# A change to a kernel

A Trainium2 kernel in Tile. Each change is traced through the code before it is run; then its result is given, and at the end why.

## The inputs

From the reference program:

~~~python
D_MODEL = 1024
BATCH = 1
SEQ = 1024
DEPTH = 2
SB_HEADS = 8
SB_HEAD_DIM = 64
SB_WIDTH = SB_HEADS * SB_HEAD_DIM
RET_HEADS = 4
RET_HEAD_DIM = 128
RET_WIDTH = RET_HEADS * RET_HEAD_DIM
EVEN_IN = 3 * SB_WIDTH + 4 * RET_WIDTH
GLA_HEADS = 4
GLA_DK = 128
GLA_DV = 256
GLA_K_WIDTH = GLA_HEADS * GLA_DK
GLA_V_WIDTH = GLA_HEADS * GLA_DV
GLA_GATE_RANK = 16
GLA_GATE_TAU = 16.0
ODD_IN = 2 * GLA_K_WIDTH + 2 * GLA_V_WIDTH + GLA_GATE_RANK
D_FF = 2816
CONV_WIDTH = 3
Q_BLOCK = 128
RET_CHUNK = 128
GLA_CHUNK = 64
ROPE_BASE = 10000.0
EPS = 1e-6
N_EVEN = (DEPTH + 1) // 2
N_ODD = DEPTH // 2
kernel_name = "hybrid_stickbreak_retention_gla_convffn"
_drawn_inputs = setup_inputs
def setup_inputs(seed: int = 0) -> dict:
    key = jax.random.key(seed)
    ks = jax.random.split(key, 20)
    f32 = jnp.float32
    def nrm(k, shape, scale):
        return jax.random.normal(k, shape, f32) * scale
    return {
        'x': nrm(ks[0], (BATCH, SEQ, D_MODEL), 1.0),
        'mix_norm_g': 1.0 + nrm(ks[1], (DEPTH, D_MODEL), 0.02),
        'even_w_in': nrm(ks[2], (N_EVEN, D_MODEL, EVEN_IN), D_MODEL ** -0.5),
        'sb_q_gain': 1.0 + nrm(ks[3], (N_EVEN, SB_HEAD_DIM), 0.02),
        'sb_k_gain': 1.0 + nrm(ks[4], (N_EVEN, SB_HEAD_DIM), 0.02),
        'ret_out_gain': 1.0 + nrm(ks[5], (N_EVEN, RET_HEAD_DIM), 0.02),
        'even_w_out': nrm(ks[6], (N_EVEN, SB_WIDTH + RET_WIDTH, D_MODEL), (SB_WIDTH + RET_WIDTH) ** -0.5),
        'odd_w_in': nrm(ks[7], (N_ODD, D_MODEL, ODD_IN), D_MODEL ** -0.5),
        'gla_w_alpha': nrm(ks[8], (N_ODD, GLA_GATE_RANK, GLA_K_WIDTH), GLA_GATE_RANK ** -0.5),
        'gla_b_alpha': nrm(ks[9], (N_ODD, GLA_K_WIDTH), 0.1),
        'gla_out_gain': 1.0 + nrm(ks[10], (N_ODD, GLA_DV), 0.02),
        'odd_w_out': nrm(ks[11], (N_ODD, GLA_V_WIDTH, D_MODEL), GLA_V_WIDTH ** -0.5),
        'ffn_norm_g': 1.0 + nrm(ks[12], (DEPTH, D_MODEL), 0.02),
        'ffn_w_up': nrm(ks[13], (DEPTH, D_MODEL, 2 * D_FF), D_MODEL ** -0.5),
        'ffn_conv_w': nrm(ks[14], (DEPTH, CONV_WIDTH, D_FF), CONV_WIDTH ** -0.5),
        'ffn_conv_b': nrm(ks[15], (DEPTH, D_FF), 0.01),
        'ffn_w_down': nrm(ks[16], (DEPTH, D_FF, D_MODEL), D_FF ** -0.5),
    }
def setup_inputs(seed=0):
    import zlib
    import numpy as np
    out = dict(_drawn_inputs(seed))
    spreads = {}
    factors = {'sb_q_gain': 8.0,
     'sb_k_gain': 8.0,
     'ret_out_gain': 4.598,
     'gla_b_alpha': 2.909,
     'gla_out_gain': 6.198,
     'ffn_norm_g': 2.784,
     'ffn_conv_b': 7.837}
    for name, (base, spread) in spreads.items():
        noise = np.random.default_rng([zlib.crc32(name.encode()), seed]).standard_normal(out[name].shape)
        drawn = base * np.exp(spread * noise) if base else spread * noise
        out[name] = __import__('jax').numpy.asarray(drawn.astype(out[name].dtype))
    for name, factor in factors.items():
        out[name] = (out[name] * factor).astype(out[name].dtype)
    return out
~~~

## The kernel

This version passes the check below. Parts that the changes do not touch are left out, as marked.

~~~python
import contextlib
import functools
import itertools
import numpy as np
import concourse.bass as bass
import concourse.tile as tile
from concourse import mybir
F32 = mybir.dt.float32
F32R = mybir.dt.float32r
BF16 = mybir.dt.bfloat16
AF = mybir.ActivationFunctionType
ALU = mybir.AluOpType
PSUM = bass.MemoryType.PSUM
P = 128
T = 1024
D = 1024
NC = 8
NF = 22
EPS = 1e-6
HALVES = (slice(0, 512), slice(512, 1024))
class Trunk:
# ... lines 22 to 28 left out
    def pj(self, name, tag="pj"):
        return self.psum.tile([P, 512], F32, tag=tag, name=name, bufs=2)
    def stat(self, name, tag="st"):
        return self.psum.tile([P, 512], F32, tag=tag, name=name, bufs=1)
    def silu(self, x):
        with self.tc.high_priority():
            self.nc.scalar.activation(x, x, AF.Silu)
# ... lines 36 to 39 left out
            raw = self.wp.tile([P, 512], F32, tag="wr", name="wr", bufs=6)[:, :n]
# ... lines 41 to 53 left out
    def unit(self, ps, ops, half, c, last=NC - 1):
        nc = self.nc
        s = HALVES[half]
        per = NC // len(ops)
        hi, lo = ops[c // per]
# ... lines 59 to 62 left out
    def begin(self, gen):
        if gen is not None:
            wait = next(gen, None)
            if wait is not None:
                self.pending.append([wait, gen])
    def tick(self):
        for x in list(self.pending):
            x[0] -= 1
            if x[0] <= 0:
                x[0] = next(x[1], None)
                if x[0] is None:
# ... lines 74 to 77 left out
    def split_parts(self, srcs, ops):
        for raw in [r for src in srcs for r in self.load_weight(src)]:
            ops.append(self.operand(raw, self.split_engine))
            yield
    def work(self, units, then=None):
        for (srcs, body), after in zip(units, [u[0] for u in units[1:]] + [then]):
            ops, parts = self.ahead or ([], None)
            self.split_engine = self.nc.vector
            for _ in parts or self.split_parts(srcs, ops):
                pass
            self.ahead, self.split_engine = None, None
            if after is not None:
# ... lines 90 to 92 left out
            for i, _ in enumerate(body(ops)):
                if i % 3 == 2 and after is not None and len(new) + len(ops) < 6:
# ... lines 95 to 103 left out
    def project(self, src, evac, tag="pj"):
        def body(ops):
            for half in range(2):
                ps = self.pj("pj", tag)
                for c in range(NC):
                    self.unit(ps, ops, half, c)
# ... lines 110 to 121 left out
    def project_tok(self, srcs, evac, tags=()):
        def body(ws):
            for tp in range(4):
                ps = self.pj("pv", tags[tp] if tp < len(tags) else "pj")
# ... lines 126 to 133 left out
    def project_tok_chunks(self, ws, norm):
        pss = [self.psum.tile([P, 512], F32, tag=t, name="pv", bufs=2) for t in ("pj", "pj", "z", "z")]
        for c in range(NC):
            for tb in range(NC):
                self.unit_tok(pss[tb // 2][:, tb % 2 * 256:(tb % 2 + 1) * 256], ws, tb, c, c == 0 and tb % 2 == 0)
                if c == NC - 1 and tb == 4:
                    norm()
        return pss
    def mean(self, name, x, hi, lo):
        nc = self.nc
        nc.scalar.copy(hi, x)
        nc.vector.tensor_tensor(lo, x, hi.bitcast(F32), op=ALU.subtract)
        ps = self.stat(name)
        nc.tensor.matmul(ps, self.ones_r, hi, start=True, stop=False)
        nc.tensor.matmul(ps, self.ones_r, lo, start=False, stop=True)
        return ps
    def rsqrt(self, out, mean, tmp, k=1.0):
        nc = self.nc
        nc.scalar.activation(out, mean, AF.Ln, scale=k, bias=self.eps)
        self.last_exp = nc.scalar.activation(out, out, AF.Exp, scale=-0.5).ins
        nc.vector.scalar_tensor_tensor(tmp, mean, EPS / k, out, op0=ALU.add, op1=ALU.mult)
        nc.vector.scalar_tensor_tensor(tmp, tmp, -0.5 * k, out, op0=ALU.mult, op1=ALU.mult)
        nc.vector.scalar_tensor_tensor(out, tmp, 1.5, out, op0=ALU.add, op1=ALU.mult)
    def norm_begin(self, pool, bufs=1, tags=("ssum0", "ssum1", "nsq")):
        self.np_, self.nbufs, self.stag, self.ntag, self.ntmp = pool, bufs, tags[0], tags[2], None
        self.ssum = [pool.tile([P, 512], F32, tag=t, name="ssum", bufs=bufs if tags[0] == tags[1] else 1)
                     for t in tags[:2]]
        self.first_sq = [True, True]
    def square_sum(self, h, add_on_pool=False, halves=(0, 1)):
        nc = self.nc
        add = (nc.gpsimd if add_on_pool else nc.vector).tensor_tensor
        for i in halves:
            s, ssum = HALVES[i], self.ssum[i]
            if self.first_sq[i]:
                nc.scalar.activation(ssum, h[:, s], AF.Square)
                self.first_sq[i] = False
                continue
            if self.ntmp is None:
                sq = self.np_.tile([P, 512], F32, tag=self.ntag, name="nsq", bufs=self.nbufs)
            else:
                sq = self.ntmp[0]
                self.ntmp = self.ntmp[1:] + [sq]
            nc.scalar.activation(sq, h[:, s], AF.Square)
            add(ssum, ssum, sq, op=ALU.add)
    def norm_chunk(self, c, h):
        nc = self.nc
        if c == 0:
            self.xhi, self.xlo = [], []
        g = self.gains[:, c:c + 1]
        hi, lo = [self.xs.tile([P, T], F32R, tag="xs", name=n, bufs=16) for n in ("xhi", "xlo")]
        for s in HALVES if c == 0 else (slice(0, T),):
            nc.scalar.activation(hi[:, s], h[:, s], AF.Copy, scale=g)
            nc.vector.scalar_tensor_tensor(lo[:, s], h[:, s], g, hi[:, s].bitcast(F32), op0=ALU.mult, op1=ALU.subtract)
        self.xhi.append(hi)
        self.xlo.append(lo)
    def norm_end(self, tok):
        nc = self.nc
        self.rstd = self.cp.tile([P, T], F32, tag="rstd", name="rstd", bufs=1)
        for s, ssum, tag in zip(HALVES, self.ssum, ("st", "O")):
            ps = self.stat("pn", tag)
            if tok:
                nc.tensor.matmul(ps, self.ones_d, ssum, start=True, stop=True)
            else:
                hi = self.np_.tile([P, 512], F32R, tag="glo", name="shi", bufs=3)
                lo = self.np_.tile([P, 512], F32R, tag="ghi" if self.ntag == self.stag else "glo", name="slo", bufs=3)
                nc.scalar.copy(hi, ssum)
                nc.vector.tensor_tensor(lo, ssum, hi.bitcast(F32), op=ALU.subtract)
                nc.tensor.matmul(ps, self.ones_r, hi, start=True, stop=False)
                nc.tensor.matmul(ps, self.ones_r, lo, start=False, stop=True)
            tmp = self.np_.tile([P, 512], F32, tag=self.ntag, name="ntmp", bufs=self.nbufs)
            self.rsqrt(self.rstd[:, s], ps, tmp)
        if tok:
            ps = self.stat("pt")
            for tb in range(NC):
                nc.tensor.matmul(ps[:, tb:tb + 1], self.ssum[tb // 4][:, tb % 4 * P:(tb % 4 + 1) * P],
                                 self.ones_d[:, 0:1], start=True, stop=True)
            self.rstd_tok = self.cp.tile([P, NC], F32, tag="rstdt", name="rstdt", bufs=1)
            tmp = self.np_.tile([P, NC], F32, tag="ntmpt", name="ntmpt", bufs=1)
            self.rsqrt(self.rstd_tok, ps[:, :NC], tmp)
    def out_left(self, wsrc, d, get, engine, early):
        nc = self.nc
        raw = {}
        def load(k):
            unit, o = {"11": (d, 0), "12": (d, 512), "21": (d + 4, 0), "22": (d + 4, 512)}[k]
            raw[k] = get(k) if k in ("21", "22") else self.wp.tile([P, 512], F32, tag="wr", name="wr", bufs=6)
            nc.sync.dma_start(raw[k], wsrc[unit][:, o:o + 512])
        def operand(k):
            return self.operand(raw[k], engine)
        def add(o, a, b, op=ALU.subtract):
            nc.gpsimd.tensor_tensor(raw[o], raw[a], raw[b], op=op)
        def sums():
            load("21")
            load("22")
            raw["s2"] = get("s2")
            add("21", "11", "21")
            add("s2", "22", "21")
        load("11")
        if early:
            sums()
            yield
        yield operand("11")
        load("12")
        if early:
            add("11", "s2", "11", ALU.add)
            yield
        yield operand("12")
        if not early:
            sums()
        yield operand("s2")
        yield operand("21")
        if not early:
            add("11", "s2", "11", ALU.add)
        yield operand("11")
        yield operand("22")
        add("12", "12", "s2")
        yield operand("12")
    def out_lefts(self, wsrc, ds, n, engine=None, early=False):
        def get(i):
            def f(k):
                if i == 0 and k != "s2" and engine is None and not early:
                    return self.wp.tile([P, 512], F32, tag="wr", name="wr", bufs=6)
# ... lines 255 to 257 left out
        ops = [self.out_left(wsrc, d, get(i), engine, early) for i, d in enumerate(ds)]
        made = [[], []]
        for _ in range(n):
            for i in range(2):
                made[i].append(next(ops[i]))
        return [itertools.chain(m, o) for m, o in zip(made, ops)]
    def out_sum(self, cat, k, c, engine):
        i, j = c, c + 4
        t1, t2 = HALVES
        x, y, w, z = cat[i][:, t1], cat[i][:, t2], cat[j][:, t1], cat[j][:, t2]
# ... lines 268 to 272 left out
    def out_hi(self, cat, k, c):
        i, j = c, c + 4
        b = cat[i if k in (1, 5, 7) else j][:, HALVES[k in (3, 5, 6)]]
# ... lines 276 to 278 left out
    def out_lo(self, cat, k, c, engine):
        i, j = c, c + 4
        b = cat[i if k in (1, 5, 7) else j][:, HALVES[k in (3, 5, 6)]]
# ... lines 282 to 291 left out
    def out_first(self, cat, res, norm, mm, gate):
        nc, tc = self.nc, self.tc
        self.xs.release()
        self.big = [None, tc.alloc_tile_pool(name="big1", bufs=1, side="right", reuse_waits="tile")]
        self.right = [{} for _ in range(4)]
        self.slot = {(c, k): o + c for k, o in ((7, 0), (5, 4), (4, 8), (1, 12), (2, 16), (3, 20), (6, 24))
                     for c in range(4)}
# ... lines 299 to 308 left out
        with tc.manual_schedule(engines=self.MANUAL):
# ... lines 310 to 328 left out
            gate(0, 0)
            silu = gate(1, 0)
            L(3, 0, v)
            sm(6, 0, v)
            gate(0, 1)
            self.after = silu, gate(1, 1)
# ... lines 335 to 345 left out
    def out_group(self, ds, ops, h, res, part, cs=range(4)):
        nc = self.nc
        t1, t2 = HALVES
        banks = {}
        begin = {}
        def product(bank, k):
            lefts = [next(o) for o in ops]
            start = (bank, 0) not in banks
            if start:
                for p in range(2):
                    banks[bank, p] = self.pj("out", {"x": "z", "y": "T", "z": "pj"}[bank])
            order = [(p, c) for c in cs for p in range(2)] if part and k == 1 else \
                [(p, c) for p in range(2) for c in cs]
            for p, c in order:
                ps = banks[bank, p]
                (hi, lo), (bh, bl) = lefts[p], self.right[c][k]
                w = slice(c * P, (c + 1) * P)
                nc.tensor.matmul(ps, hi[:, w], bh, start=(start and c == cs[0]), stop=False, skip_group_check=True)
                nc.tensor.matmul(ps, hi[:, w], bl, start=False, stop=False, skip_group_check=True)
                nc.tensor.matmul(ps, lo[:, w], bh, start=False, stop=(c == cs[-1]), skip_group_check=True)
        def sums(block, bank, end):
            for p, d in enumerate(ds):
                d, s = d + (4 if block[0] == "2" else 0), HALVES[block[1] == "2"]
# ... lines 369 to 375 left out
        product("x", 1)
# ... lines 377 to 379 left out
        product("y", 2)
        if not part:
            sums("11", "y", True)
        product("x", 6)
        sums("21", "x", False)
        yield
        product("z", 7)
# ... lines 387 to 390 left out
        product("x", 5)
        sums("22", "x", True)
        product("z", 4)
        sums("21", "z", True)
        product("x", 3)
        sums("12", "x", True)
    def sb_qk(self, pool, begin=None):
# ... lines 398 to 401 left out
        def split(st, s, ts, key):
            gain = self.cols[:, key:key + 1]
            for hd in range(2):
                own = rows[hd]
                nc.scalar.activation(ts[hd][own, s], st[own], AF.Copy, scale=gain[own])
            for hd in range(2):
# ... lines 408 to 410 left out
                nc.vector.scalar_tensor_tensor(low, st[own], gain[own], t.bitcast(F32), op0=ALU.mult, op1=ALU.subtract)
# ... lines 412 to 414 left out
        def evac(tp, ps):
# ... lines 416 to 421 left out
            for j in range(2):
                js = slice(j * 256, (j + 1) * 256)
                nc.scalar.activation(e[1][:, js], ps[:, js], AF.Square, scale=rt[:, j:j + 1])
# ... lines 425 to 444 left out
            s = HALVES[tp // 2]
            yield 2
            for i, ts in enumerate((q, k)):
                st = self.stat("st")
                for j in range(4):
                    o = j % 2 * 256 + i * P
                    nc.tensor.transpose(st[:, j * P:(j + 1) * P], es[tp - 1 + j // 2][:, o:o + P], self.ident)
                split(st, s, ts, i)
                yield 3
        return q, k, evac
    def sb_attend(self, q, k, v, vc, cat, pool):
        nc = self.nc
        old, ob = [None, None], [None]
        def front(qb, hd, b, e, end):
# ... lines 459 to 469 left out
            nc.scalar.activation(rest, z, AF.Sigmoid, scale=-1.0)
            self.last_sig = nc.scalar.activation(w, z, AF.Sigmoid).ins
            if e == end:
                first = 1.0
            else:
                first = r[:, n:n + 1]
                nc.vector.tensor_copy(first, old[hd][:, 0:1])
            nc.vector.tensor_tensor_scan(rest[:, ::-1], rest[:, ::-1], self.zeros[:, :n], first,
# ... lines 478 to 484 left out
            tp = self.psum.tile([P, 512], F32, tag="T", name="T", bufs=2)
# ... lines 486 to 491 left out
        def out(wt, qb, hd, b, e, end):
            n = e - b
            if qb % 4 == 0 and hd == 0 and e == end:
                ob[0] = self.psum.tile([P, 512], F32, tag="O", name="O", bufs=1)
# ... lines 496 to 516 left out
    def ret_rope(self, src, pool):
        nc = self.nc
        rot = self.lp.tile([P, T], F32, tag="L", name="rot", bufs=10)
        def evac(half, ps):
            s = HALVES[half]
# ... lines 522 to 528 left out
    def ret_attend(self, h, q, k, v, vc, cat, pool, com):
# ... lines 530 to 534 left out
        for s in HALVES:
            tp = self.psum.tile([P, 512], F32, tag="T", name="kzT", bufs=2)
# ... lines 537 to 539 left out
            nc.scalar.activation(kz[:, s], tp, AF.Copy, scale=zeta)
            yield 1
        state = None
        for half, s in enumerate(HALVES):
            sc = self.psum.tile([P, 512], F32, tag="T", name="sc", bufs=2)
# ... lines 545 to 547 left out
            st = pool.tile([P, 512], F32, tag="st", name="st", bufs=2)
            nc.vector.scalar_tensor_tensor(
                st.rearrange("p (a b) -> p a b", b=P), sc.rearrange("p (a b) -> p a b", b=P), dcol,
                self.causal.unsqueeze(1).broadcast_to([P, 4, P]), op0=ALU.mult, op1=ALU.mult)
            yield 1
            ob = self.psum.tile([P, 512], F32, tag="O", name="ro", bufs=1)
            for j in range(4):
# ... lines 555 to 558 left out
                nc.tensor.matmul(ob[:, js], vn, st[:, js], start=True, stop=(n == 0))
# ... lines 560 to 578 left out
            nc.scalar.activation(o, ob, AF.Copy, scale=self.cols[:, 2:3])
            def norm(s=s, sq=sq, o=o, last=(h == 3 and half == 1)):
# ... lines 581 to 586 left out
                ps = self.stat("rs")
# ... lines 588 to 596 left out
                nc.scalar.activation(e, e, AF.Exp, scale=-0.5)
# ... lines 598 to 610 left out
    def gate_products(self):
        ps = [self.pj("pj") for _ in range(2)]
        ops, parts = self.ahead
        for _ in parts:
            pass
        def mms():
            for c in (0, *range(NC - 1, 0, -1)):
                for half in range(2):
                    self.unit(ps[half], ops, half, c, last=1)
# ... lines 620 to 622 left out
    def gate(self, cat, res, pool, ps, mm):
        nc, norm = self.nc, self.last_norm
        self.lefts = self.out_lefts(self.a["wo_e"], (0, 1), 2)
        u = [None, None]
        def evac(half, step):
            s = HALVES[half]
            if step == 0:
                t = pool.tile([P, 512], F32, tag="e0", name="e0", bufs=2)
                nc.vector.tensor_tensor(t, ps[half], self.rstd[:, s], op=ALU.mult)
                u[half] = t
                i = nc.scalar.activation(t, t, AF.Silu)
                if half == 1:
                    with self.tc.issue_after(i.ins):
                        nc.scalar.preload_act_table_set("natural_log_exp_and_others")
                return i.ins
            else:
                return nc.vector.tensor_tensor(cat[7][:, s], cat[7][:, s], u[half], op=ALU.mult).ins
        return self.out_first(cat, res, norm, mm, evac)
# ... lines 641 to 645 left out
        neg = self.wp.tile([P, 512], F32, tag="wr", name="neg", bufs=6)[:, :P]
# ... lines 647 to 651 left out
    def even_mixer(self, pss, res):
# ... lines 653 to 655 left out
        def values(com, u, tags=()):
            v = com.tile([P, NC, 256], F32, tag="v", name="v", bufs=2)
            def evac(tp, ps):
                for tb in (2 * tp, 2 * tp + 1):
                    nc.scalar.activation(v[:, tb, :], ps[:, tb % 2 * 256:(tb % 2 + 1) * 256], AF.Copy,
                                         scale=self.rstd_tok[:, tb:tb + 1])
            return v, self.project_tok([a["we_v"][u, 0], a["we_v"][u, 1]], evac, tags)
        with tc.tile_pool(name="lp", bufs=1, reuse_waits="tile") as self.lp, \
                tc.tile_pool(name="com", bufs=1, reuse_waits="tile") as com:
            self.mixer_constants(com)
            with tc.tile_pool(name="sb", bufs=1, reuse_waits="tile") as pool:
# ... lines 667 to 677 left out
                def raw_gate(h):
                    def evac(half, ps):
                        c = cat[4 + h][:, HALVES[half]]
                        nc.vector.tensor_tensor(c, ps, self.rstd[:, HALVES[half]], op=ALU.mult)
# ... lines 682 to 698 left out
                nc.gpsimd.tensor_tensor(self.cos, self.cos, self.rstd, op=ALU.mult)
                nc.gpsimd.tensor_tensor(self.sin, self.sin, self.rstd, op=ALU.mult)
# ... lines 701 to 721 left out
            with tc.tile_pool(name="ret", bufs=1, reuse_waits="tile") as pool:
# ... lines 723 to 746 left out
                group = self.gate(cat, res, com, ps, mm)
        return cat, group
    def gla_block(self, d, half, h):
        c, g = d % 4, self.gains[:, 2 * NC + d:2 * NC + d + 1]
        s = HALVES[half]
# ... lines 752 to 758 left out
    def direct(self, c, k, x, g):
        nc = self.nc
        hi, lo = self.right[c][k] = self.op(self.slot[c, k])
        nc.scalar.activation(hi, x, AF.Copy, scale=g)
# ... lines 763 to 769 left out
    def gla_mixed(self, cs, h, keep=()):
        nc = self.nc
        t1, t2 = HALVES
        t = {}
        for i, c in enumerate(cs):
            ga, gb = [self.gains[:, 2 * NC + d:2 * NC + d + 1] for d in (c, c + 4)]
            x, y, z = h[c][:, t1], keep[i] if keep else h[c][:, t2], h[c + 4][:, t2]
            t[c] = x, y, z
            nc.vector.tensor_scalar(x, x, ga, None, op0=ALU.mult)
            nc.vector.scalar_tensor_tensor(y, h[c][:, t2], ga, x, op0=ALU.mult, op1=ALU.subtract)
# ... lines 780 to 789 left out
        for c in cs:
            z, w = t[c][2], h[c + 4][:, t1]
# ... lines 792 to 799 left out
    def project_pair(self, u, v, fin, pool, s2, ahead=False):
        nc = self.nc
        ops = self.up_operands(self.pair_raw(u, v), s2)
        if ahead:
            ops = iter(list(ops))
        banks = {}
        def product(bank, k):
            hi, lo = next(ops)
            start = bank not in banks
            if start:
                banks[bank] = self.psum.tile([P, 512], F32, tag="T" if bank == "z" else "pj", name="pp", bufs=2)
            ps = banks[bank]
            for c in range(4):
                bh, bl = self.right[c][k]
                w = slice(c * P, (c + 1) * P)
                nc.tensor.matmul(ps, hi[:, w], bh, start=(start and c == 0), stop=False, skip_group_check=True)
                nc.tensor.matmul(ps, hi[:, w], bl, start=False, stop=False, skip_group_check=True)
                nc.tensor.matmul(ps, lo[:, w], bh, start=False, stop=(c == 3), skip_group_check=True)
            return ps
# ... lines 819 to 821 left out
        p, p2, p7 = [pool.tile([P, 512], F32, tag=t, name=t, bufs=1) for t in ("p", "p2", "p7")]
        nc.scalar.copy(p, product("x", 1))
        yield
        fin("11", add(product("y", 2), p))
        yield
        nc.scalar.copy(p2, product("x", 6))
        yield
        nc.scalar.copy(p7, product("z", 7))
        yield
        fin("22", add(product("x", 5), p7))
        yield
        fin("21", add(product("z", 4), p2))
        yield
        fin("12", product("x", 3))
# ... lines 836 to 843 left out
        return self.up_operands(raw, self.wp.tile([P, 512], F32, tag="wr", name="ws", bufs=6))
    def gla_values(self, s, ops, vt):
        nc = self.nc
        banks = {}
        def product(bank, k):
            hi, lo = next(ops)
            start = bank not in banks
            if start:
                tag = {"x": "pj", "y": "z", "z": "T"}[bank]
                banks[bank] = [self.psum.tile([P, 512], F32, tag=tag, name="pv", bufs=2) for _ in range(2)]
            for i in range(4):
                ps = banks[bank][i // 2][:, (i % 2) * 256:(i % 2 + 1) * 256]
                t = slice(i * P, (i + 1) * P)
                for j in range(2):
                    bh, bl = self.right[2 * s + j][k]
                    w = slice(j * 256, (j + 1) * 256)
                    nc.tensor.matmul(ps, bh[:, t], hi[:, w], start=(start and j == 0 and i % 2 == 0), stop=False,
                                     skip_group_check=True)
                    nc.tensor.matmul(ps, bl[:, t], hi[:, w], start=False, stop=False, skip_group_check=True)
                    nc.tensor.matmul(ps, bh[:, t], lo[:, w], start=False, stop=(j == 1), skip_group_check=True)
        def out(bank, t, cols, first=False):
            for i in range(4):
# ... lines 866 to 868 left out
                if first and s == 0:
# ... lines 870 to 872 left out
        product("x", 1)
        out("x", 0, 0, True)
        yield
        product("y", 2)
        out("y", 0, 0)
        yield
        product("x", 6)
        out("x", 0, 1, True)
        yield
        product("z", 7)
        out("z", 1, 1, True)
        yield
        product("x", 5)
        out("x", 1, 1)
        yield
        product("z", 4)
        out("z", 0, 1)
        yield
        product("x", 3)
        out("x", 1, 0, True)
    def gla_decay(self, h, ga, pool, fac):
        nc = self.nc
        bias = self.cols[:, 8 + h:9 + h]
        eq, ek = [self.ap.tile([P, T], F32, tag="ac", name=n, bufs=8) for n in ("eq", "ek")]
        for s in HALVES:
            ps = self.stat("al", ("st", "O")[s.start > 0])
            nc.tensor.matmul(ps, self.walpha[:, h * P:(h + 1) * P], ga[:, s], start=True, stop=True)
            l, sp = eq[:, s], ek[:, s]
            nc.scalar.activation(l, ps, AF.Abs, bias=bias)
            nc.vector.tensor_scalar(sp, ps, bias, 0.0, op0=ALU.add, op1=ALU.min)
            nc.scalar.activation(l, l, AF.Exp, scale=-1.0)
            nc.scalar.activation(l, l, AF.Ln, bias=1.0)
# ... lines 905 to 909 left out
        nc.scalar.activation(fac[:, :7], fac[:, :7], AF.Exp, scale=-1.0 / 16)
        mid = pool.tile([P, NC], F32, tag="mid", name="mid", bufs=2)
        nc.vector.tensor_copy(mid, sp3[:, :, 63])
        nc.vector.tensor_tensor(sp3, sp3, mid.unsqueeze(2).broadcast_to([P, NC, P]), op=ALU.subtract)
        nc.scalar.activation(eq, ek, AF.Exp, scale=-1.0 / 16)
        nc.scalar.activation(ek, ek, AF.Exp, scale=1.0 / 16)
        nc.vector.tensor_tensor(eq, eq, self.rstd, op=ALU.mult)
        nc.gpsimd.tensor_tensor(ek, ek, self.rstd2, op=ALU.mult)
        return eq, ek
    def gla_qk(self, h, eq, ek, pool, s2):
        nc = self.nc
        def fin(block, x):
            s = HALVES[block in ("12", "22")]
# ... lines 923 to 928 left out
    def gla_gates(self, h, o, pool, s2, later=None):
        nc = self.nc
        def fin(block, x):
            s = HALVES[block in ("12", "22")]
            c = o[block[0] == "2"]
            t = pool.tile([P, 512], F32, tag="p", name="p", bufs=1) if block == "12" else x
            nc.vector.tensor_tensor(t, x, self.rstd[:, s], op=ALU.mult)
            nc.vector.tensor_tensor(c[:, s], c[:, s], t, op=ALU.mult)
            nc.scalar.activation(t, t, AF.Exp, scale=-1.0)
            nc.scalar.activation(t, t, AF.Ln, bias=1.0)
            nc.scalar.activation(t, t, AF.Exp, scale=-1.0)
            if later is None:
# ... lines 941 to 943 left out
        return self.project_pair(self.a["wod_t"][8 + 2 * h], self.a["wod_t"][9 + 2 * h], fin, pool, s2,
                                 later is not None)
    def gla_attend(self, h, q, k, v, fac, pool):
# ... lines 947 to 950 left out
        for s in HALVES:
# ... lines 952 to 957 left out
        for half, s in enumerate(HALVES):
            sc = self.psum.tile([P, 512], F32, tag="T", name="gsc", bufs=2)
# ... lines 960 to 962 left out
            st = pool.tile([P, 512], F32, tag="st", name="gst", bufs=2)
            nc.vector.tensor_tensor(
                st.rearrange("p (a b) -> p a b", b=P), sc.rearrange("p (a b) -> p a b", b=P),
                self.causal.unsqueeze(1).broadcast_to([P, 4, P]), op=ALU.mult)
            ob = [self.psum.tile([P, 512], F32, tag="z", name="go", bufs=2) for _ in range(2)]
            for j in range(4):
# ... lines 969 to 971 left out
                for eh in range(2):
                    es = slice(eh * P, (eh + 1) * P)
                    nc.tensor.matmul(ob[eh][:, js], v[:, n, vo + eh * P:vo + (eh + 1) * P], st[:, js],
# ... lines 975 to 977 left out
                if n < NC - 1:
                    cb = self.psum.tile([P, 512], F32, tag="O", name="gcb", bufs=1)[:, :256]
# ... lines 980 to 991 left out
            for eh in range(2):
                nc.scalar.activation(cat[eh][:, s], ob[eh], AF.Copy, scale=self.cols[:, 3 + eh:4 + eh])
# ... lines 994 to 1003 left out
    def odd_mixer(self, start, dec, outs, res):
# ... lines 1005 to 1007 left out
        h, first, mixed, keep = start
        def decay_input():
# ... lines 1010 to 1014 left out
            ps = [self.pj("pa") for _ in range(2)]
            t = self.rstd2[:32, :512]
            def add(o, k, first, last):
                for c in range(4):
                    hi, lo = self.right[c][k]
                    c += 4 * (k in (2, 3))
                    nc.tensor.matmul(o[:32], w[:, c * 32:c * 32 + 32], hi, start=(first and c % 4 == 0), stop=False,
# ... lines 1022 to 1030 left out
            for x, s in zip((t, ps[0][:32]), HALVES):
                raw = dp.tile([32, 512], F32, tag="gr", name="gr", bufs=1)
                nc.vector.tensor_tensor(raw, x, self.rstd[:32, s], op=ALU.mult)
# ... lines 1034 to 1039 left out
        for _ in self.gla_values(0, first, v[0]):
# ... lines 1041 to 1045 left out
        self.norm_end(False)
        keep.release()
        self.np_.release()
        ops = self.value_operands(0, 1)
        ops = itertools.chain([next(ops) for _ in range(1)], ops)
# ... lines 1051 to 1068 left out
        nc.vector.tensor_tensor(self.rstd2, self.rstd, self.rstd, op=ALU.mult)
        work = self.gla_values(1, ops, v[0])
# ... lines 1071 to 1089 left out
        p2 = pool("gla2")
        later = []
        for h in range(4):
# ... lines 1093 to 1102 left out
            o = self.gla_attend(h, *e[h], v[h // 2], fac[h], p2)
# ... lines 1104 to 1110 left out
        p2.release()
        self.lg = pool("lg", "right")
# ... lines 1113 to 1120 left out
        old, self.slot = self.right, dict(zip([(c, k) for k in (1, 2, 3, 6, 7, 5, 4) for c in range(4)], free))
# ... lines 1122 to 1125 left out
        def product(right):
            self.right = right
            next(gates)
            self.right = new
# ... lines 1130 to 1132 left out
        product(old)
        self.lefts = self.out_lefts(a["wo_o"], (0, 1), 0, early=True)
        made = [[], []]
        def left():
            for m, o in zip(made, self.lefts):
                m.append(next(o))
        self.h = []
        group = self.out_group((0, 1), [itertools.chain(iter(m), o) for m, o in zip(made, self.lefts)],
                               self.h, res, True, (0, 1, 3, 2))
        with tc.manual_schedule(engines=self.MANUAL):
            for c in range(4):
                tsum(5, c, g)
            product(old)
            product(old)
# ... lines 1147 to 1154 left out
            product(old)
# ... lines 1156 to 1168 left out
            product(old)
            product(old)
# ... lines 1171 to 1179 left out
            product(old)
# ... lines 1181 to 1226 left out
    def ffn_direct(self, c, k, h, gi):
        nc = self.nc
        d, s = {1: (c, HALVES[0]), 2: (c + 4, HALVES[0]), 3: (c + 4, HALVES[1])}[k]
        g = self.gains[:, gi * NC + d:gi * NC + d + 1]
        hi, lo = self.right[c][k] = self.op(self.slot[c, k])
        nc.scalar.activation(hi, h[d][:, s], AF.Copy, scale=g)
        nc.vector.scalar_tensor_tensor(lo, h[d][:, s], g, hi.bitcast(F32), op0=ALU.mult, op1=ALU.subtract)
    def ffn_mixed(self, cs, h, gi, tmp):
        nc = self.nc
        t1, t2 = HALVES
# ... lines 1237 to 1243 left out
        for c in cs:
            ga, gb = [self.gains[:, gi * NC + d:gi * NC + d + 1] for d in (c, c + 4)]
            x, y, z = t[c] = tmp(c)
            v.tensor_scalar(x, h[c][:, t1], ga, None, op0=ALU.mult)
            v.scalar_tensor_tensor(y, h[c][:, t2], ga, x, op0=ALU.mult, op1=ALU.subtract)
            v.scalar_tensor_tensor(z, h[c + 4][:, t2], gb, y, op0=ALU.mult, op1=ALU.subtract)
# ... lines 1250 to 1256 left out
        for c in cs:
            z = t[c][2]
            gb = self.gains[:, gi * NC + c + 4:gi * NC + c + 5]
            v.scalar_tensor_tensor(z, h[c + 4][:, t1], gb, z, op0=ALU.mult, op1=ALU.subtract)
# ... lines 1261 to 1269 left out
                self.nc.sync.dma_start(raw[k], src)
            else:
                raw[k] = self.load_weight(src, 512)[0]
        return raw
    def up_operands(self, raw, s2):
        g = self.nc.gpsimd.tensor_tensor
        a11, a12, a21, a22 = [raw[k] for k in ("11", "12", "21", "22")]
        yield self.operand(a11)
        yield self.operand(a12)
        g(a21, a11, a21, op=ALU.subtract)
        g(s2, a22, a21, op=ALU.subtract)
        yield self.operand(s2)
        yield self.operand(a21)
        g(a11, s2, a11, op=ALU.add)
        yield self.operand(a11)
        yield self.operand(a22)
        g(a12, a12, s2, op=ALU.subtract)
        yield self.operand(a12)
    def ffn_up(self, layer, j, pools, gout, stores, first=None, mid=None, stats=None):
        nc = self.nc
        cw = self.conv[:, j * 4:j * 4 + 4]
        t1, t2 = HALVES
        pool = pools[0]
        u = pool.tile([P, T + 2], F32, tag="u", name="u", bufs=1)
        nc.vector.memset(u[:, 0:2], 0.0)
        if first is None:
            s2 = pool.tile([P, 512], F32, tag="s2", name="s2", bufs=1)
            ops = self.up_operands(self.up_weights(layer, j), s2)
            for store in stores:
                store()
            del stores[:]
        else:
            ops = first
        banks = {}
        def product(bank, k):
            hi, lo = next(ops)
            start = bank not in banks
            if start:
                banks[bank] = self.pj("up", ("z", "T")[self.nup % 2])
                self.nup += 1
            ps = banks[bank]
            for c in range(4):
                bh, bl = self.right[c][k]
                w = slice(c * P, (c + 1) * P)
                nc.tensor.matmul(ps, hi[:, w], bh, start=(start and c == 0), stop=False, skip_group_check=True)
                nc.tensor.matmul(ps, hi[:, w], bl, start=False, stop=False, skip_group_check=True)
                nc.tensor.matmul(ps, lo[:, w], bh, start=False, stop=(c == 3), skip_group_check=True)
            return ps
        def ev(out, x, y, op=ALU.add):
            nc.vector.tensor_tensor(out, x, y, op=op)
        p = pool.tile([P, 512], F32, tag="p", name="p", bufs=1)
        x = product("x", 1)
# ... lines 1322 to 1346 stand in the diff
        o = sum(self.GROUPS[:g])
        return [(m, 2 * (o + m)) for m in range(self.GROUPS[g])]
    def load_a(self, g, k, m):
        if g >= len(self.GROUPS) or m >= self.GROUPS[g]:
            return
        j = self.pairs(g)[m][1]
        src = self.a["wdn"][self.dlayer, j + (k in ("12", "22"))]
        if k in ("11", "12"):
            t = self.wp.tile([P, 512], F32, tag="wr", name="wr", bufs=6)
        else:
            t = self.stage_a(g, m, "a" + k)
        self.nc.sync.dma_start(t, src[:, HALVES[k in ("21", "22")]])
        self.da[g, m, k] = t
    def load_b(self, g, k, m):
        if g >= len(self.GROUPS) or m >= self.GROUPS[g]:
            return
        j = self.pairs(g)[m][1]
        src = self.gsp[j + (k in ("21", "22"))]
        if k in ("11", "21"):
            t = self.lg.tile([P, 512], F32, tag={"11": "ghi", "21": "glo"}[k], name="gb", bufs=3)
        else:
            t = self.stage(f"b{k}{m}")
        self.db[g, m, k] = t
        return self.nc.sync.dma_start(t, src[:, HALVES[k in ("12", "22")]]).ins
    def mix_a(self, g, k, m):
        tt = self.nc.gpsimd.tensor_tensor
        a11, a21, a22 = [self.da[g, m, i] for i in ("11", "21", "22")]
        if k == 1:
            tt(a21, a11, a21, op=ALU.subtract)
        else:
            s2 = self.da[g, m, "s2"] = self.da.get((g, m, "s2")) or self.stage_a(g, m, "s2")
            tt(s2, a22, a21, op=ALU.subtract)
    def mix_b(self, g, m):
        tt = self.nc.vector.tensor_tensor
        b11, b12, b22 = [self.db[g, m, i] for i in ("11", "12", "22")]
        t2 = self.db.get((g, m, "t2")) or self.stage(f"t2{m}")
        self.db[g, m, "t2"] = t2
        tt(b12, b22, b12, op=ALU.subtract)
        tt(t2, b12, b11, op=ALU.add)
    def prep_a(self, g, k, m):
        if m >= self.GROUPS[g]:
            return
        tt = self.nc.gpsimd.tensor_tensor
        a11, a12, a21, a22, s2 = [self.da.get((g, m, i)) for i in ("11", "12", "21", "22", "s2")]
        if k == 5:
            tt(a11, s2, a11, op=ALU.add)
        elif k == 3:
            tt(a12, a12, s2, op=ALU.subtract)
        self.dops[g, k, m] = self.operand({1: a11, 2: a12, 6: s2, 7: a21, 5: a11, 4: a22, 3: a12}[k])
        if g > 0 and k in (1, 2):
            self.mix_a(g, k, m)
        if k in (7, 5, 4, 3):
            self.load_a(g + 1, {7: "21", 5: "11", 4: "22", 3: "12"}[k], m)
    def prep_b(self, g, k, m):
# ... lines 1401 to 1404 left out
        b11, b12, b21, b22, t2 = [self.db.get((g, m, i)) for i in ("11", "12", "21", "22", "t2")]
        if k == 5:
            tt(b11, b22, t2, op=ALU.subtract)
        elif k == 4:
            tt(b21, b21, t2, op=ALU.subtract)
        x = {1: b11, 2: b21, 6: t2, 7: b12, 5: b11, 4: b21, 3: b22}[k]
# ... lines 1411 to 1418 left out
    def ffn_down(self, h, after, before_last):
        nc = self.nc
        steps = [(g, k) for g in range(len(self.GROUPS)) for k in self.ORDER]
        sets = [("z", "z", "T", "T"), ("pj", "pj", "O", "st")]
        banks = {}
        t1, t2 = HALVES
        target = {1: (0, t1), 2: (0, t1), 6: (4, t1), 7: (4, t2), 5: (4, t2), 4: (4, t1), 3: (0, t2)}
        def multiply(g, k, m, n):
            start, end = m == 0 and k in (1, 2, 7), m == self.GROUPS[g] - 1
            bank = {1: "x", 6: "x", 5: "x", 3: "x", 2: "y", 7: "z", 4: "z"}[k]
            if start:
                tag = sets[(g + (k == 1)) % 2][n]
                banks[bank, n] = self.psum.tile([P, 512], F32, tag=tag, name="dn",
                                                bufs=2 if tag in ("z", "T", "pj") else 1)
# ... lines 1433 to 1465 left out
    def layer(self, cat, group, wout, res, gi, layer, after, final, gsp):
# ... lines 1467 to 1470 left out
            self.lg = pool("lg")
            self.rr = pool("rr")
        h = self.h
        if not final:
            self.big[0] = pool("big0", "right")
            for k in (7, 5, 4):
                for c in range(4):
                    self.right[c][k] = self.op(self.slot[c, k])
            with tc.issue_after(self.before):
                self.lefts[:] = [itertools.chain([next(o) for _ in range(2)], o) for o in self.lefts]
            h += [self.ap.tile([P, T], F32, tag="ac", name="h", bufs=8) for d in range(NC)]
            with contextlib.ExitStack() as st:
                for i in self.after:
                    st.enter_context(tc.issue_after(i))
                for k in (None, 7, 5, 4):
                    if k is not None:
                        self.out_right(cat, k, range(4))
                    next(group, None)
        begin = self.last_sum
        for _ in self.out_group((2, 3), self.out_lefts(wout, (2, 3), 0, nc.vector), h, res, False):
            pass
        self.rr.release()
        free = [self.slot[c, k] for k in self.ORDER for c in range(4)]
        self.slot = dict(zip([(c, k) for c in range(2) for k in (1, 2, 3, 6, 7, 5, 4)] +
                             [(c, k) for k in (1, 3, 2, 6, 7, 5, 4) for c in (2, 3)], free))
        self.right = [{} for _ in range(4)]
        wk = [pool("wk0"), pool("wk1")]
        s2 = wk[0].tile([P, 512], F32, tag="s2", name="s2", bufs=1)
        ops = self.up_operands(self.up_weights(layer, 0), s2)
        ops = itertools.chain([next(ops) for _ in range(2)], ops)
        self.norm_begin(self.lg, 3, ("glo", "glo", "glo"))
        t = wk[1].tile([P, T], F32, tag="uc", name="nsq", bufs=1)
        self.ntmp = [t[:, s] for s in HALVES] + [self.lg.tile([P, 512], F32, tag="glo", name="nsq", bufs=3)]
        def tmp(c):
            if c < 3:
                return [self.lg.tile([P, 512], F32, tag="ghi", name="bt", bufs=3) for _ in range(3)]
            u, v = [wk[1].tile([P, T], F32, tag="g", name="bt", bufs=2) for _ in range(2)]
            return u[:, :512], u[:, 512:], v[:, :512]
        for c in range(2):
            with tc.issue_after(begin):
                for k in (1, 2, 3):
                    self.ffn_direct(c, k, h, gi)
                self.square_sum(h[c], add_on_pool=True)
                self.square_sum(h[c + 4], add_on_pool=True)
                self.ffn_mixed((c,), h, gi, tmp)
        for k in (1, 3, 2):
            for c in (2, 3):
                self.ffn_direct(c, k, h, gi)
        def mid():
            with contextlib.ExitStack() as st:
                for i in self.ffn_mixed((2, 3), h, gi, tmp):
                    st.enter_context(tc.issue_after(i))
                for d in (2, 3, 6, 7):
                    self.square_sum(h[d])
        first = [ops, mid, lambda: self.norm_end(False)]
        self.nup = 0
        self.conv = wk[0].tile([P, NF * 4], F32, name="conv")
        nc.sync.dma_start(self.conv, self.a["conv"][layer])
        self.dlayer, self.gsp = layer, gsp
        self.da, self.db, self.dops = {}, {}, {}
        stores = []
        for j in range(NF):
            stores.append(self.ffn_up(layer, j, wk, gsp[j], stores if j < NF - 1 else [],
                                      *(first if j == 0 else ())))
            if j == NF - 2:
                for k in ("11", "21"):
                    for m in range(3):
                        self.load_b(0, k, m)
        for k in ("11", "12"):
            for m in range(3):
                self.load_a(0, k, m)
        for p in wk[::-1]:
            p.release()
        self.dslot = self.slot
        left = [pool("sw"), pool("sa0"), pool("sa1")]
        names = [f"{n}{m}" for m in range(3) for n in ("a21", "a22", "b12", "b22")] + ["s21", "t21"]
        tags = [(self.slot[3, k] >= 12, f"s{self.slot[3, k]}{t}") for k in self.ORDER for t in "hl"]
        place = dict(zip(names, tags))
        def stage(name):
            p, tag = (self.big[place[name][0]], place[name][1]) if name in place else (left[0], name)
            return p.tile([P, 512], F32, tag=tag, name="sg", bufs=1)
        def stage_a(g, m, tag):
            if g == 0 or m == 2:
                return stage(f"{tag}{m}")
            return left[1 + m].tile([P, 512], F32, tag=tag, name="a", bufs=1)
        self.stage, self.stage_a = stage, stage_a
        for m in (2, 0):
            self.da[0, m, "s2"] = stage(f"s2{m}")
            self.db[0, m, "t2"] = stage(f"t2{m}")
        for m in range(3):
            self.load_a(0, "21", m)
            self.load_a(0, "22", m)
            self.load_b(0, "12", m)
            loaded = self.load_b(0, "22", m)
        for m in range(3):
            self.prep_a(0, 1, m)
            self.prep_b(0, 1, m)
        for m in range(3):
            self.mix_a(0, 1, m)
            self.mix_a(0, 2, m)
            self.mix_b(0, m)
        with tc.issue_after(loaded):
            for store in stores:
                store()
        def before_last():
            if not final:
                with tc.issue_after(self.last_hi):
                    nc.scalar.preload_act_table_set("natural_log_exp_and_others")
                free = [self.slot[c, k] for c in (2, 3) for k in self.ORDER] + \
                    [self.slot[c, k] for k in self.ORDER for c in (0, 1)]
                self.slot = dict(zip([(c, k) for k in (1, 3, 2) for c in range(4)] +
# ... lines 1582 to 1593 left out
        ops = self.value_operands(0, 0)
        first = itertools.chain([next(ops) for _ in range(3)], ops)
        self.vp = pool("vp", "right")
        keep = pool("keep")
        mixed = self.gla_mixed((0, 1), h, [self.lg.tile([P, 512], F32, tag="ghi", name="y", bufs=3),
                                           keep.tile([P, 512], F32, name="y")])
        next(mixed)
        return h, first, mixed, keep
    def run(self):
        nc, tc, a = self.nc, self.tc, self.a
        with tc.tile_pool(name="cp", bufs=1) as self.cp, \
                tc.tile_pool(name="ap", bufs=1) as self.ap, \
                tc.tile_pool(name="wp", bufs=1) as self.wp, \
                tc.tile_pool(name="dp", bufs=1, space=bass.MemoryType.DRAM) as dp:
            self.psum = tc.alloc_tile_pool(name="psm", bufs=1, space=PSUM)
# ... lines 1609 to 1615 left out
            ps = self.psum.tile([P, 512], F32, tag="T", name="warm", bufs=2)
# ... lines 1617 to 1620 left out
            for c in range(NC):
                t = self.ap.tile([P, T], F32, tag="ac", name="x", bufs=8)
                if c == 0:
                    wraw = self.load_weight(a["we_v"][4, 0][:, :512], 512)
                    wpre.append(self.operand(wraw[0], nc.vector))
                    for s in HALVES:
# ... lines 1627 to 1637 left out
            ones = self.wp.tile([P, 512], F32, tag="wr", name="ones", bufs=6)[:, :P]
# ... lines 1639 to 1652 left out
            with tc.tile_pool(name="nrm0", bufs=1, reuse_waits="tile") as np_:
# ... lines 1654 to 1659 left out
                pss = self.project_tok_chunks(wpre, lambda: self.norm_end(True))
# ... lines 1661 to 1663 left out
            def after0(d, s, h):
                nc.sync.dma_start(spill[d][:, s], h[d][:, s])
                self.gla_block(d, HALVES.index(s), h[d])
# ... lines 1667 to 1693 left out
    lg = np.log1p(-np.exp2(-5.0 - np.arange(4)))
# ... lines 1695 to 1748 left out
~~~

## The check

Each version is built for the chip and then run in the instruction-level simulator with its race detector on. The run must end, and the outputs must be finite and agree with the reference within bounds. A version can fail by a data race, a semaphore race, a deadlock, NaN or inf, wrong values, a read of memory that it has not written, or a refusal by the build. The simulator fills memory that was never written with NaN and refuses most reads of bytes that still belong to an earlier tile. Tile gives a tile its slot at its first write; tiles of one tag take their slots in the order in which the code first writes them, while other ready work may be reordered; a deadlock over slots is found when the kernel is built.

## Change 1, to the kernel above

~~~diff
--- before.py
+++ after.py
@@ -1322,25 +1322,34 @@
         nc.scalar.copy(p, x)
         if first is not None:
             mid()
-        ev(u[:, 2:514], product("y", 2), p)
+        y = product("y", 2)
+        ev(y, y, p)
         p2 = pool.tile([P, 512], F32, tag="p2", name="p2", bufs=1)
         p7 = pool.tile([P, 512], F32, tag="p7", name="p7", bufs=1)
+        g = pools[1].tile([P, T], F32, tag="g", name="g", bufs=2)
+        def gate(s, x):
+            o = s.start
+            ev(u[:, 2 + o:514 + o], x, self.rstd[:, s], ALU.mult)
+            c = self.pj("uc")
+            nc.scalar.activation(c, u[:, o:o + 512], AF.Identity, scale=cw[:, 0:1], bias=cw[:, 3:4])
+            nc.vector.scalar_tensor_tensor(c, u[:, o + 1:o + 513], cw[:, 1:2], c, op0=ALU.mult, op1=ALU.add)
+            nc.vector.scalar_tensor_tensor(c, u[:, o + 2:o + 514], cw[:, 2:3], c, op0=ALU.mult, op1=ALU.add)
+            self.silu(c)
+            ev(g[:, s], c, self.rstd[:, s], ALU.mult)
+        if first is None:
+            gate(t1, y)
         nc.scalar.copy(p2, product("x", 6))
         nc.scalar.copy(p7, product("z", 7))
-        uc = pools[1].tile([P, T], F32, tag="uc", name="uc", bufs=1)
-        g = pools[1].tile([P, T], F32, tag="g", name="g", bufs=2)
-        ev(g[:, t2], product("x", 5), p7)
-        ev(g[:, t1], product("z", 4), p2)
+        v2 = self.stat("v2", "O")
+        ev(v2, product("x", 5), p7)
+        v1 = product("z", 4)
+        ev(v1, v1, p2)
         if first is not None:
             stats()
-        ev(u[:, 2:514], u[:, 2:514], self.rstd[:, t1], ALU.mult)
-        ev(u[:, 514:], product("x", 3), self.rstd[:, t2], ALU.mult)
-        nc.scalar.activation(uc, u[:, 0:T], AF.Identity, scale=cw[:, 0:1], bias=cw[:, 3:4])
-        nc.vector.scalar_tensor_tensor(uc, u[:, 1:T + 1], cw[:, 1:2], uc, op0=ALU.mult, op1=ALU.add)
-        nc.vector.scalar_tensor_tensor(uc, u[:, 2:T + 2], cw[:, 2:3], uc, op0=ALU.mult, op1=ALU.add)
-        self.silu(uc)
-        ev(uc, uc, self.rstd, ALU.mult)
-        ev(g, g, uc, ALU.mult)
+            gate(t1, y)
+        ev(g[:, t1], v1, g[:, t1], ALU.mult)
+        gate(t2, product("x", 3))
+        ev(g[:, t2], v2, g[:, t2], ALU.mult)
         return lambda: nc.sync.dma_start(gout, g)
     GROUPS = (3, 3, 3, 2)
     def pairs(self, g):
~~~

### Trace

1. Hunk contents, in the diff's order.
 - `ev(u[:, 2:514], product("y", 2), p)` becomes `y = product("y", 2)` and `ev(y, y, p)`, so the sum stays in its PSUM bank.
 - `g` (wk1, tag "g", bufs 2) is now created earlier.
 - A helper `gate(s, x)` writes half of `u`, takes `c = self.pj("uc")` (PSUM tag "pj", bufs 2), does the convolution and silu there, and writes `g[:, s]`.
 - For `first is None`, `gate(t1, y)` runs before products 6 and 7.
 - The `uc` tile (wk1, tag "uc") goes.
 - `v2 = self.stat("v2", "O")` takes PSUM tag "O", bufs 1. `v1` is the z bank, updated in place.
 - For the first j, `stats()` and then `gate(t1, y)` follow v1.
 - At the end come `ev(g[:, t1], v1, ...)`, `gate(t2, product("x", 3))` and `ev(g[:, t2], v2, ...)`.

2. Is the arithmetic kept? The old result was g = (raw value) * silu(conv) * rstd. The new one puts silu(conv) * rstd into `g[:, s]` and multiplies it by v1 or v2. For t1, o = 0: u columns 2:514 are written, and the taps read 0:512, 1:513 and 2:514. For t2, o = 512: columns 514:1026 are written, and the taps read 512:1024, 513:1025 and 514:1026. `u` is T + 2 = 1026 wide. The two columns that t2 borrows, 512 and 513, come from gate t1, which runs earlier in both branches. The values agree with the old formula.

3. Are the in-place PSUM writes harmful to accumulation? Bank x takes products 1, 6, 5, 3 in turn, and the new code only reads x into p, p2, v2 and gate. Bank y has product 2 alone, so `ev(y, y, p)` comes after its last matmul. Bank z takes 7, then 4, and `ev(v1, v1, p2)` follows 4. No later matmul adds onto a bank that the Vector engine has changed.

4. Are the operands legal? `ev(y, y, p)` has one PSUM input and one SBUF input. `ev(v2, x, p7)`, `ev(v1, v1, p2)`, `ev(g, c, rstd)` and `ev(g, v1, g)` also have one PSUM input each. The two `scalar_tensor_tensor` calls read u from SBUF and c from PSUM, with a [P, 1] column of `cw`. All outputs in PSUM are fp32. The Trainium skill (PSUM page) allows at most one PSUM tensor input per VectorE instruction and 4-byte writes there, so these are legal. No GpSimd instruction touches the new tiles. A 512-column fp32 tile is exactly one 2 KiB bank.

5. Are there enough banks? The tags are "pj" 2, "z" 2, "T" 2, "O" 1, "st" 1, which makes 8. No tag is added. Each call of `ffn_up` draws three z/T banks by `self.nup % 2`. For j = 0, x = z, y = T, z = z (nup 0, 1, 2). For j = 1, x = T, y = z, z = T. In j = 1, y takes a "z" slot after j = 0's x and z. The first of those, x, ends its life at `gate(t2, product("x", 3))`, which needs nothing from j = 1. The rotation has no cycle of its own. For j = 1 and later, `gate(t1, y)` releases y early.

6. Tag "pj" in steady state: gate t1 and gate t2 each write a c, read it into g and free it. For a normal j, c depends on u, `cw` and `self.rstd`, all available. No later holder of "pj" feeds an earlier one.

7. Tag "O" in steady state, for instance j = 10. v2 is first written by `ev(v2, product("x", 5), p7)` and last read by `ev(g[:, t2], v2, g[:, t2], ALU.mult)`. Between them stand product 4, gate t1 (already done) and product 3 with gate t2, and none of these takes "O". The next v2, in j = 11, waits for this release, which closes on its own.

8. Tag "O" for j = 0, where `stats` is not None. The call is `self.ffn_up(layer, j, wk, gsp[j], ..., *(first if j == 0 else ()))` with `first = [ops, mid, lambda: self.norm_end(False)]`. So `stats()` is `norm_end(False)`. What does it take? `for s, ssum, tag in zip(HALVES, self.ssum, ("st", "O")): ps = self.stat("pn", tag)`. The second trip, for t2, asks for "O", with bufs=1 by `stat`'s own definition. Who holds "O" then? `ev(v2, product("x", 5), p7)` stands before `stats()`, so v2 is first written first and has the only slot.

9. When is v2 released? After its last accessor, `ev(g[:, t2], v2, g[:, t2], ALU.mult)`. That instruction reads `g[:, t2]`, written inside `gate(t2, ...)` by `ev(g[:, s], c, self.rstd[:, s], ALU.mult)`; the gate also begins with `ev(u[:, 514:1026], x, self.rstd[:, t2], ALU.mult)`. `self.rstd` is the tile that `norm_end` has just made, and its half t2 is written by `self.rsqrt(self.rstd[:, s], ps, tmp)` from the "pn" tile on "O". The chain is: matmul into pn (t2) waits for v2's slot; v2's last read waits for `g[:, t2]`; that waits for `rstd[:, t2]`; that waits for the matmul into pn (t2). This is a closed cycle.

10. Can reordering break it? First writes of one tag keep the code's order, so pn (t2) cannot take "O" ahead of v2. Could the gate read an older rstd? No: `self.rstd` is rebound by `norm_end` before `gate` looks it up at call time. Could v2 be in another bank? `stat` passes `tag=tag`, so it is the same tag in the same pool `self.psum`. The old code had no holder of "O" here: x5 + p7 went to `g[:, t2]` in SBUF.

11. The other half: pn (t1) uses "st", which nothing in the new code holds, so `rstd[:, t1]` can be made and gate t1 can run. Only half t2 is stuck. Bank y stays live in "T" until gate t1 for j = 0, and `norm_end(False)` takes no "T"; the unprinted part of `mid()` is ffn_mixed, whose visible lines use SBUF tiles. Tag "g": c = 3 in `tmp` takes both slots in `mid()`, and `g` waits for their last reads, which do not depend on g.

12. Weighing: values, operand rules and bank count all close. The cycle over "O" in the first `ffn_up` call holds on every schedule and is met when slots are allotted, before any simulation. The forecast is a deadlock found at the build.

Verdict before the run: it deadlocks (chance of passing: 3 in 100).

### Result

The version deadlocked.

~~~text
DeadlockException: Deadlock detected!
Tile u_6765 (needed by I-6766, InstMemset from kernel.py::1294) is waiting for a slot of tag 'u' (without tag= or offset=, a tile's tag is its name) of pool 'wk0' (bufs=1); all of that tag's slots are held by u_6535.
Tile sg_10121 (needed by I-10122, InstDMACopy from kernel.py::1367) is waiting for a slot of tag 's3h' of pool 'big0' (bufs=1); all of that tag's slots are held by op_6513.
Tile sg_10123 (needed by I-10124, InstDMACopy from kernel.py::1367) is waiting for a slot of tag 's3l' of pool 'big0' (bufs=1); all of that tag's slots are held by op_6514.
Tile sg_10137 (needed by I-10138, InstDMACopy from kernel.py::1367) is waiting for a slot of tag 's21h' of pool 'big1' (bufs=1); all of that tag's slots are held by op_6585.
Tile sg_10139 (needed by I-10140, InstDMACopy from kernel.py::1367) is waiting for a slot of tag 's21l' of pool 'big1' (bufs=1); all of that tag's slots are held by op_6586.
Tile sg_10129 (needed by I-10130, InstDMACopy from kernel.py::1367) is waiting for a slot of tag 's9h' of pool 'big0' (bufs=1); all of that tag's slots are held by op_6567.
Tile wr_7242 (needed by I-7243, InstDMACopy from kernel.py::41) is waiting for a slot of tag 'wr' (without tag= or offset=, a tile's tag is its name) of pool 'wp' (bufs=6); all of that tag's slots are held by wr_6768, wr_6774, wr_6926, wr_6932, wr_7084, wr_7090.
Tile sg_10131 (needed by I-10132, InstDMACopy from kernel.py::1367) is waiting for a slot of tag 's9l' of pool 'big0' (bufs=1); all of that tag's slots are held by op_6568.
Tile pn_6719 (needed by I-6724, InstMatmult from kernel.py::201) is waiting for a slot of tag 'O' of pool 'psm' (bufs=1); all of that tag's slots are held by v2_6669.
Tile wr_7086 (needed by I-7087, InstDMACopy from kernel.py::1270) is waiting for a slot of tag 'ghi' of pool 'lg' (bufs=3); all of that tag's slots are held by slo_6721, wr_6770, wr_6928.
[cut]
~~~

## Trying a fix

Steps 8 to 10 found this fault: pn_6719, needed by the matmul I-6724, waits for tag 'O', which v2_6669 holds. The u, wr and sg waits printed beside it likely follow. The first call needs v2 outside "O"; "pj" has two slots and norm_end takes none.

~~~diff
--- before.py
+++ after.py
@@ -1341,5 +1341,5 @@
         nc.scalar.copy(p2, product("x", 6))
         nc.scalar.copy(p7, product("z", 7))
-        v2 = self.stat("v2", "O")
+        v2 = self.stat("v2", "O") if first is None else self.pj("v2")
         ev(v2, product("x", 5), p7)
         v1 = product("z", 4)
~~~

With v2 on "pj" in the first call, pn for t2 finds "O" free, so rstd is completed. v2 keeps one "pj" slot while the two c tiles take the other in turn; c of t1 is released without needing v2. No bank or operand rule changes. The remaining risk is a fault behind the deadlock, such as one in unprinted lines or a later slot wait, and it looks small. Chance of passing: 88 in 100.

The patched version passed the check.

The run confirms that the in-place sums, the half gates and v2 on "pj" for j = 0 pass together; the patched version was not run on a chip. The patch cures the fault for the check. It gives up the second "pj" slot for the two c tiles while v2 is live. "The first call needs v2 outside "O"" is too strong: `stats()` could also be called before v2's first write, which was not tried.

## Why change 1 failed

The deciding rule is the check's own: a tile gets its slot at its first write, and tiles of one tag are first written in code order. With one slot under "O", a holder whose last read needs what a later tile of that tag produces can never be freed. Before the change, x5 + p7 went straight to `g[:, t2]` in SBUF, so nothing in `ffn_up` held "O" across `stats()`.

On a chip. The build stops while the instructions are being ordered, so no program exists and nothing reaches a chip.

The trace in hindsight. The forecast was right. Steps 8 and 9 decided it, and step 10 closed the ways out. Recounted: three z/T banks per call, so j = 0 takes z, T, z and j = 1 takes T, z, T; eight banks in all; `u` columns 2:514 and 514:1026. The patched version keeps the in-place sums, the half gates and the "pj" tiles for c, so its pass supports steps 2 to 6 in the simulator; it also keeps v2 on "O" for every later j, as step 7 weighed. Step 11 rested partly on left-out lines of `ffn_mixed`, for when tag "g" is freed. The trace named no second fault, and the patched version's run showed none.

To carry over. When a change keeps a value in the last free slot of a tag, in PSUM or SBUF, while other code runs, list the tags which that code takes; open a callback as it is passed for that trip (here only j = 0). If it takes the same tag, check whether the last reads of the tiles that hold the slots depend on what the later tile of that tag produces.
